# A change to a kernel

A Trainium2 kernel in Tile. Each change is traced through the code before it is run; then its result is given, and at the end why.

## The inputs

From the reference program:

~~~python
D_MODEL = 2048
BATCH = 1
SEQ = 256
DEPTH = 1
ATTN_WIDTH = D_MODEL // 2
CONV_WIDTH = D_MODEL - ATTN_WIDTH
HEAD_DIM = 128
N_HEADS = ATTN_WIDTH // HEAD_DIM
IN_COLS = 3 * ATTN_WIDTH + 2 * CONV_WIDTH
BLOCK = 256
TOP_BLOCKS = 3
Q_CHUNK = 16
CONV_K = 31
N_BUCKETS = 32
MAX_DISTANCE = 128
N_GROUPS = 4
EXPERTS_PER_GROUP = 8
N_EXPERTS = N_GROUPS * EXPERTS_PER_GROUP
EXPERT_TOP_K = 2
D_EXPERT = 256
PLE_DIM = 256
ALPHA = (2 * DEPTH) ** 0.25
BETA = (8 * DEPTH) ** -0.25
LN_EPS = 1e-5
kernel_name = "hymba_moba_conformer_hmoe_deepnorm"
_drawn_inputs = setup_inputs
def setup_inputs(seed: int = 0) -> dict:
    key = jax.random.key(seed)
    ks = jax.random.split(key, 24)
    f32 = jnp.float32
    nrm = lambda k, shape, s: jax.random.normal(k, shape, f32) * s
    return {
        "x": nrm(ks[0], (BATCH, SEQ, D_MODEL), 1.0),
        "p": nrm(ks[1], (DEPTH, BATCH, SEQ, PLE_DIM), 1.0),
        "w_in": nrm(ks[2], (DEPTH, D_MODEL, IN_COLS), D_MODEL ** -0.5),
        "conv_w": nrm(ks[3], (DEPTH, CONV_K, CONV_WIDTH), CONV_K ** -0.5),
        "conv_b": nrm(ks[4], (DEPTH, CONV_WIDTH), 0.02),
        "conv_ln_g": 1.0 + nrm(ks[5], (DEPTH, CONV_WIDTH), 0.02),
        "conv_ln_b": nrm(ks[6], (DEPTH, CONV_WIDTH), 0.02),
        "w_out": nrm(ks[7], (DEPTH, ATTN_WIDTH + CONV_WIDTH, D_MODEL), BETA * D_MODEL ** -0.5),
        "rel_bias": nrm(ks[8], (N_BUCKETS, N_HEADS), 0.5),
        "ln1_g": 1.0 + nrm(ks[9], (DEPTH, D_MODEL), 0.02),
        "ln1_b": nrm(ks[10], (DEPTH, D_MODEL), 0.02),
        "router_g_w": nrm(ks[11], (DEPTH, D_MODEL, N_GROUPS), D_MODEL ** -0.5),
        "router_g_b": nrm(ks[12], (DEPTH, N_GROUPS), 0.01),
        "router_e_w": nrm(ks[13], (DEPTH, D_MODEL, N_EXPERTS), D_MODEL ** -0.5),
        "router_e_b": nrm(ks[14], (DEPTH, N_EXPERTS), 0.01),
        "expert_w_gu": nrm(ks[15], (DEPTH, N_EXPERTS, D_MODEL, 2 * D_EXPERT), D_MODEL ** -0.5),
        "expert_w_down": nrm(ks[16], (DEPTH, N_EXPERTS, D_EXPERT, D_MODEL), BETA * D_EXPERT ** -0.5),
        "ln2_g": 1.0 + nrm(ks[17], (DEPTH, D_MODEL), 0.02),
        "ln2_b": nrm(ks[18], (DEPTH, D_MODEL), 0.02),
        "ple_w": nrm(ks[19], (DEPTH, PLE_DIM, D_MODEL), 0.5 * PLE_DIM ** -0.5),
        "ple_gate_w": nrm(ks[20], (DEPTH, D_MODEL, D_MODEL), D_MODEL ** -0.5),
    }
def setup_inputs(seed=0):
    import zlib
    import numpy as np
    out = dict(_drawn_inputs(seed))
    spreads = {}
    factors = {'conv_b': 3.532,
     'conv_ln_g': 6.003,
     'conv_ln_b': 5.896,
     'router_g_b': 6.491,
     'router_e_b': 5.383,
     'ln2_g': 2.909,
     'ln2_b': 2.928}
    for name, (base, spread) in spreads.items():
        noise = np.random.default_rng([zlib.crc32(name.encode()), seed]).standard_normal(out[name].shape)
        drawn = base * np.exp(spread * noise) if base else spread * noise
        out[name] = __import__('jax').numpy.asarray(drawn.astype(out[name].dtype))
    for name, factor in factors.items():
        out[name] = (out[name] * factor).astype(out[name].dtype)
    return out
~~~

## The kernel

This version passes the check below. Parts that the changes do not touch are left out, as marked.

~~~python
# ... lines 1 to 4 stand in the diff
from concourse import mybir
from concourse._compat import with_exitstack
F32 = mybir.dt.float32
F32R = mybir.dt.float32r
I32 = mybir.dt.int32
AF = mybir.ActivationFunctionType
ALU = mybir.AluOpType
AX = mybir.AxisListType
SP = mybir.EngineType.SP
P = 128
T = 256
NT = 2
D = 2048
KT = D // P
NH = 8
CT = 8
CONV_K = 31
NE = 32
EPG = 8
NG = 4
CH = 512
NCH = D // CH
NB = 32
# ... lines 28 to 37 stand in the diff
    nf = np.maximum(n, me).astype(np.float32)
    large = me + (np.log(nf / np.float32(me)) / np.log(128 / me) * (NB - me)).astype(np.int32)
    large = np.minimum(large, NB - 1)
    return np.where(n < me, n, large)
def _constants():
    cols, where = [], {}
    def put(name, a):
        full = np.zeros((P, a.shape[1]), np.float32)
        full[: a.shape[0]] = a
        where[name] = (sum(c.shape[1] for c in cols), a.shape[1])
# ... lines 48 to 56 stand in the diff
    put("iota", np.tile(np.arange(P), (P, 1)))
    put("descg", np.tile(NG - np.arange(NG), (P, 1)))
    put("desce", np.tile(NE - np.arange(NE), (P, 1)))
    e = np.arange(NE)
    st = np.isin(e, STATIC)
    kmul = np.where(st, 0, NE)
    kadd = np.where(st, -1 - e, NE - 1 - e)
    put("kmul", np.tile(kmul, (P, 1)))
    put("kadd", np.tile(kadd, (P, 1)))
# ... lines 66 to 71 stand in the diff
    oh[_t5_bucket(dist), i] = (dist >= 0)
    oh[NB] = dist < 0
# ... lines 74 to 111 stand in the diff
        return t
# ... lines 113 to 121 stand in the diff
        PE.matmul(o, lh, rh, start=start, stop=False)
        PE.matmul(o, lh, rl, start=False, stop=False)
        PE.matmul(o, ll, rh, start=False, stop=stop)
    def rstd_of(var, r, tmp):
        ACT.activation(r, var, AF.Sqrt, bias=epsc, scale=1.0)
        DVE.reciprocal(r, r)
        DVE.tensor_scalar(tmp, var, EPS, None, op0=ALU.add)
        DVE.tensor_tensor(tmp, tmp, r, op=ALU.mult)
        DVE.tensor_tensor(tmp, tmp, r, op=ALU.mult)
# ... lines 131 to 173 stand in the diff
                kt = hf * 8 + k
                a, b = X(kt)
                mm3(o, wh[:, k * P:(k + 1) * P], wl[:, k * P:(k + 1) * P], a, b, kt == 0, kt == KT - 1)
        return o
    ypad = CONV_K - 1
    yall = ap.tile([P, CT, T], F32, tag="yall", name="yall")
# ... lines 180 to 198 stand in the diff
                wh, wl = wsplit(w[:, hf * 1024:(hf + 1) * 1024], f"wsv{c}{g}{hf}")
                for k in range(2):
                    kt = g * 4 + hf * 2 + k
                    a, b = X(kt)
                    for t in range(NT):
                        ts_ = slice(t * P, (t + 1) * P)
                        rh, rl = wh[:, k * CH:(k + 1) * CH], wl[:, k * CH:(k + 1) * CH]
# ... lines 206 to 237 stand in the diff
        DVE.scalar_tensor_tensor(pr[:, 0:P], s[:, 0:P], SCALE, biasn[:, h, P:T], op0=ALU.mult, op1=ALU.add)
        DVE.scalar_tensor_tensor(pr[:, P:], s[:, P:P + T], SCALE, biasn[:, h], op0=ALU.mult, op1=ALU.add)
        nm = ap.tile([P, 2], F32, tag="nm", bufs=2, name=f"nm{h}")
        DVE.tensor_reduce(nm[:, 0:1], pr[:, 0:P], axis=AX.X, op=ALU.max, negate=True)
        DVE.tensor_reduce(nm[:, 1:2], pr[:, P:], axis=AX.X, op=ALU.max, negate=True)
        sm = ap.tile([P, 2], F32, tag="sm", bufs=2, name=f"sm{h}")
        ACT.activation(pr[:, 0:P], pr[:, 0:P], AF.Exp, bias=nm[:, 0:1], accum_out=sm[:, 0:1])
        ACT.activation(pr[:, P:], pr[:, P:], AF.Exp, bias=nm[:, 1:2], accum_out=sm[:, 1:2])
# ... lines 246 to 274 stand in the diff
                wh, wl = wsplit(w[:, hf * 1024:(hf + 1) * 1024], f"wso{c}{g}{hf}")
                for k in range(2):
                    kt = g * 4 + hf * 2 + k
                    first = gi == 0 and hf == 0 and k == 0
                    last = gi == 3 and hf == 1 and k == 1
                    for t in range(NT):
                        ts_ = slice(t * P, (t + 1) * P)
                        rh, rl = wh[:, k * CH:(k + 1) * CH], wl[:, k * CH:(k + 1) * CH]
                        mm3(o[t], mixh[kt][:, ts_], mixl[kt][:, ts_], rh, rl, first, last)
        for t in range(NT):
            cs = slice(c * CH, (c + 1) * CH)
# ... lines 286 to 331 stand in the diff
    DVE.tensor_copy(lg, lps)
    G_ = lg[:, :, 0:NG]
    E_ = lg[:, :, NG:]
    def rt(name, n, pool=None):
        return (pool or bp).tile([P, NT, n], F32, name=name)
    def bc(a, n):
        return a.to_broadcast([P, NT, n])
    def cb(name, n):
        return C(name).unsqueeze(1).to_broadcast([P, NT, n])
    def first_max(src, desc, n, name):
        m = rt(f"{name}m", 1)
        DVE.tensor_reduce(m, src, axis=AX.X, op=ALU.max)
        q = rt(f"{name}q", n)
        DVE.tensor_tensor(q, src, bc(m, n), op=ALU.is_equal)
        DVE.tensor_tensor(q, q, cb(desc, n), op=ALU.mult)
        mq = rt(f"{name}mq", 1)
        DVE.tensor_reduce(mq, q, axis=AX.X, op=ALU.max)
        oh = rt(f"{name}oh", n)
        DVE.tensor_tensor(oh, q, bc(mq, n), op=ALU.is_equal)
# ... lines 351 to 353 left out
    DVE.tensor_tensor(gd, G_, bc(gm, NG), op=ALU.subtract)
    ACT.activation(gd, gd, AF.Exp)
    pg_ = rt("pg_", 1)
    DVE.tensor_reduce(pg_, gd, axis=AX.X, op=ALU.add)
# ... lines 358 to 367 left out
    DVE.tensor_tensor(el2, el2, el, op=ALU.add)
    m2, oh2 = first_max(el2, "desce", NE, "f")
    rr = rt("rr", 1)
    DVE.tensor_tensor(rr, m2, m1, op=ALU.subtract)
    ACT.activation(rr, rr, AF.Exp)
    den = rt("den", 1)
    DVE.tensor_scalar(den, rr, 1.0, None, op0=ALU.add)
    DVE.tensor_tensor(den, den, pg_, op=ALU.mult)
# ... lines 376 to 378 left out
    DVE.tensor_tensor(c2, c1, rr, op=ALU.mult)
    Aas = rt("Aas", NE)
    DVE.tensor_tensor(Aas, oh1, oh2, op=ALU.add)
    comb = rt("comb", NE, rp)
    cmb2 = rt("cmb2", NE)
# ... lines 384 to 395 stand in the diff
    krow = bp.tile([NE, NE], F32, name="krow")
    DVE.tensor_tensor(krow, cnt[:NE, 0:NE], C("kmul")[:NE], op=ALU.mult)
    DVE.tensor_tensor(krow, krow, C("kadd")[:NE], op=ALU.add)
    kcol = bp.tile([NE, 1], F32, name="kcol")
    DVE.tensor_scalar(kcol, cnt[:NE, 64:65], C("kmulc")[:NE], C("kaddc")[:NE], op0=ALU.mult, op1=ALU.add)
    kgt = bp.tile([NE, NE], F32, name="kgt")
    DVE.tensor_scalar(kgt, krow, kcol, None, op0=ALU.is_gt)
    rank = bp.tile([NE, 1], F32, name="rank")
# ... lines 404 to 410 stand in the diff
    pm = rt("pm", NE)
# ... lines 412 to 424 stand in the diff
    sc = rp.tile([P, 2, NT, NE], F32, name="sc")
    DVE.tensor_copy(sc, srt)
    poss = sc[:, 0]
    combs = sc[:, 1]
    for t in range(NT):
# ... lines 430 to 510 stand in the diff
                for t in range(NT):
                    for hx in (hh, hl):
                        PE.matmul(xp[:, k].rearrange("p (b s) -> p b s", b=2),
                                  hx[t][:, kt * P:(kt + 1) * P], S[:, t, :, :P],
                                  start=i == 0, stop=i == 3)
                        i += 1
            xs = cp.tile([P, 2, T], F32, tag="XT", bufs=10, name=f"XT{name}{q}")
            if q % 2:
                ACT.copy(xs, xp)
# ... lines 520 to 630 stand in the diff
                        ts_ = slice(t * P, (t + 1) * P)
                        rh, rl = wh[:, k * CH:(k + 1) * CH], wl[:, k * CH:(k + 1) * CH]
                        mm3(o[t], h2h[:, kt, ts_], h2l[:, kt, ts_], rh, rl, kt == 0, kt == KT - 1)
# ... lines 634 to 642 stand in the diff
    a = {k: np.asarray(v) for k, v in i.items()}
    xx = a["x"][0]
    w = a["w_in"][0]
    d = {}
    d["xT"] = f(xx.T.reshape(2, 8, P, T).transpose(0, 2, 1, 3).reshape(2, P, D))
    d["x"] = f(xx)
    sm = np.zeros((P, _SN), np.float32)
    def put(name, v):
        o, n = _SW[name]
        sm[:v.shape[0], o:o + n] = v.reshape(v.shape[0], n)
    put("convw", a["conv_w"][0].T.reshape(CT, P, CONV_K).transpose(1, 0, 2))
# ... lines 654 to 656 left out
    rw = np.concatenate([a["router_g_w"][0], a["router_e_w"][0]], 1)
# ... lines 658 to 674 left out
def kernel(**inputs):
# ... lines 676 to 680 left out
    for name, a in _layout(inputs).items():
        arrays[f"in_{name}_dram"] = a
        args.append(nc.dram_tensor(f"in_{name}_dram", a.shape, mybir.dt.from_np(a.dtype), kind="ExternalInput").ap())
# ... lines 684 to 688 left out
~~~

## The check

Each version is built for the chip and then run in the instruction-level simulator with its race detector on. The run must end, and the outputs must be finite and agree with the reference within bounds. A version can fail by a data race, a semaphore race, a deadlock, NaN or inf, wrong values, a read of memory that it has not written, or a refusal by the build. The simulator fills memory that was never written with NaN and refuses most reads of bytes that still belong to an earlier tile. Tile gives a tile its slot at its first write; tiles of one tag take their slots in the order in which the code first writes them, while other ready work may be reordered; a deadlock over slots is found when the kernel is built.

## Change 1, to the kernel above

~~~diff
--- before.py
+++ after.py
@@ -1,4 +1,4 @@
-from contextlib import ExitStack
+from contextlib import ExitStack, contextmanager
 import numpy as np
 import concourse.bass as bass
 import concourse.tile as tile
@@ -28,10 +28,14 @@
 EPS = 1e-5
 ALPHA = 2.0 ** 0.25
 SCALE = P ** -0.5
-RING = 4
+RING = 6
 STATIC = (0,)
 N_DENSE = 3
-CAPS = {128: (3, 7), 64: (7, 15), 32: (15, 31)}
+BLOCKS = (((15, 32), (3, 128)), ((7, 64), (19, 32)), ((4, 128), (9, 64)),
+          ((23, 32), (5, 128)), ((11, 64), (6, 128)), ((13, 64), (27, 32)))
+SIDE_FROM, SIDE_EVERY = 6, 6
+CONV_LATE = 600
+CNORM_AT = 5
 def _t5_bucket(n):
     n = np.maximum(n, 0)
     me = NB // 2
@@ -48,9 +52,7 @@
         cols.append(full)
     p = np.arange(P)
     put("ident", np.eye(P))
-    put("anti", np.eye(P)[::-1])
     put("ones", np.ones((P, P)))
-    put("avg", np.full((P, P), 1.0 / (CT * P)))
     put("tri", (p[:, None] < p[None, :]).astype(np.float32))
     put("st64", (p[:, None] % 64 == np.arange(64)[None]).astype(np.float32))
     put("st32", (p[:, None] % 32 == np.arange(32)[None]).astype(np.float32))
@@ -66,6 +68,8 @@
     put("kmulc", kmul[:, None])
     put("kaddc", kadd[:, None])
     put("ecol", e[:, None])
+    put("anti", np.eye(P)[::-1])
+    put("avg", np.full((P, P), 1.0 / (CT * P)))
     i = np.arange(384)
     dist = 255 - i
     oh = np.zeros((NB + 1, 384), np.float32)
@@ -74,38 +78,50 @@
     put("bucket", oh)
     return np.concatenate(cols, 1).astype(np.float32), where
 _CONST, _CW = _constants()
-_SMALLS = (("convw", CT * CONV_K), ("convb", CT), ("clng", CT), ("clnb", CT),
-           ("rw", KT * 36), ("rb", 1), ("relb", NH), ("pT", 2 * T))
+_CE = _CW["anti"][0]
+_SMALLS = (("convw", CT * CONV_K), ("convb", CT), ("clng", CT), ("clnb", CT), ("relb", NH),
+           ("rw", KT * 36), ("rb", 1), ("pT", 2 * T))
 _SW, _o = {}, 0
 for _n, _s in _SMALLS:
     _SW[_n] = (_o, _s)
     _o += _s
 _SN = _o
+_SE = _SW["rw"][0]
 @with_exitstack
 def tile_trunk(ctx, tc, xT, x, smalls, consts, win_m, win_v, wout, lnrows,
                gu, dn, plew, wgate, out):
     nc = tc.nc
     PE, ACT, DVE, POOL = nc.tensor, nc.scalar, nc.vector, nc.gpsimd
+    @contextmanager
+    def later(off):
+        p = tc.cur_priority
+        tc.cur_priority = p + off
+        yield
+        tc.cur_priority = p
     base = ctx.enter_context(tc.tile_pool(name="base", bufs=1))
     ringp = ctx.enter_context(tc.tile_pool(name="ring", bufs=RING))
-    wsp = ctx.enter_context(tc.tile_pool(name="ws", bufs=2))
-    ps = ctx.enter_context(tc.tile_pool(name="ps", bufs=4, space=bass.MemoryType.PSUM))
+    ps = ctx.enter_context(tc.tile_pool(name="ps", bufs=1, space=bass.MemoryType.PSUM))
     dram = ctx.enter_context(tc.tile_pool(name="dram", bufs=1, space=bass.MemoryType.DRAM))
-    cst = base.tile([P, _CONST.shape[1]], F32, name="cst")
-    sml = base.tile([P, _SN], F32, name="sml")
+    rp = ctx.enter_context(tc.tile_pool(name="rp", bufs=1, side="right"))
+    NC1 = _CE
+    cst = base.tile([P, NC1], F32, name="cst")
     z = [base.tile([P, D], F32, name=f"z{t}") for t in range(NT)]
+    epsc = base.tile([P, 1], F32, name="epsc")
+    DVE.memset(epsc, EPS)
+    stM, stA, stB, stW = ExitStack(), ExitStack(), ExitStack(), ExitStack()
+    mp = stM.enter_context(tc.tile_pool(name="mp", bufs=1, side="right"))
+    wsp = stW.enter_context(tc.tile_pool(name="ws", bufs=2))
+    ap = stA.enter_context(tc.tile_pool(name="ap", bufs=1))
+    cst2 = ap.tile([P, _CONST.shape[1] - NC1], F32, name="cst2")
+    sml = ap.tile([P, _SE], F32, name="sml")
     def C(name):
         o, n = _CW[name]
-        return cst[:, o:o + n]
+        return cst[:, o:o + n] if o < NC1 else cst2[:, o - NC1:o - NC1 + n]
     def S_(name):
         o, n = _SW[name]
         return sml[:, o:o + n]
-    epsc = base.tile([P, 1], F32, name="epsc")
-    DVE.memset(epsc, EPS)
-    def acc(shape, name):
-        return ps.tile(shape, F32, tag="a", name=name)
-    def aux(shape, name):
-        return ps.tile(shape, F32, tag="b", name=name)
+    def pst(shape, name, tag):
+        return ps.tile(shape, F32, tag=tag, bufs={"g": 3, "d": 2, "x": 3}[tag], name=name)
     def load(src, name):
         t = ringp.tile([P, D], F32, tag="ring", name=name)
         nc.sync.dma_start(t, src)
@@ -113,9 +129,11 @@
     def split(src, h, l):
         ACT.copy(h, src)
         DVE.tensor_tensor(l, src, h.bitcast(F32), op=ALU.subtract)
-    def wsplit(src, name):
-        h = wsp.tile([P, D // 2], F32R, tag="wh", name=f"{name}h")
-        l = wsp.tile([P, D // 2], F32R, tag="wl", name=f"{name}l")
+    def wsplit(src, name, pool=None):
+        n = src.shape[-1]
+        pool = pool or wsp
+        h = pool.tile([P, n], F32R, tag="wh", bufs=2, name=f"{name}h")
+        l = pool.tile([P, n], F32R, tag="wl", bufs=2, name=f"{name}l")
         split(src, h, l)
         return h, l
     def mm3(o, lh, ll, rh, rl, start, stop):
@@ -131,43 +149,19 @@
         DVE.tensor_scalar(tmp, tmp, -0.5, 1.5, op0=ALU.mult, op1=ALU.add)
         DVE.tensor_tensor(r, r, tmp, op=ALU.mult)
     xstage = [load(xT[i], f"xT{i}") for i in range(2)]
-    nc.sync.dma_start(sml, smalls)
-    nc.sync.dma_start(cst, consts)
-    stB = ExitStack()
-    stM = ExitStack()
-    stA = ExitStack()
-    rp = ctx.enter_context(tc.tile_pool(name="rp", bufs=1, side="right"))
-    mp = stM.enter_context(tc.tile_pool(name="mp", bufs=1))
-    ap = stA.enter_context(tc.tile_pool(name="ap", bufs=1))
     xh = [ap.tile([P, 8, T], F32R, name=f"xh{i}") for i in range(2)]
     xl = [ap.tile([P, 8, T], F32R, name=f"xl{i}") for i in range(2)]
     for i in range(2):
-        split(xstage[i].rearrange("p (k t) -> p k t", k=8), xh[i], xl[i])
+        for q in range(4):
+            qs = slice(2 * q, 2 * q + 2)
+            split(xstage[i].rearrange("p (k t) -> p k t", k=8)[:, qs], xh[i][:, qs], xl[i][:, qs])
     def X(kt):
         return xh[kt // 8][:, kt % 8], xl[kt // 8][:, kt % 8]
     mixh = [mp.tile([P, T], F32R, name=f"mixh{i}") for i in range(KT)]
     mixl = [mp.tile([P, T], F32R, name=f"mixl{i}") for i in range(KT)]
-    relm = ap.tile([NB + 1, NH], F32, name="relm")
-    DVE.memset(relm, -1e30)
-    DVE.tensor_copy(relm[:NB], S_("relb")[:NB])
-    wps = aux([P, CH], "wps")
-    PE.matmul(wps[:NH, :384], relm, C("bucket")[:NB + 1], start=True, stop=True)
-    wsb = ap.tile([NH, 384], F32, name="wsb")
-    ACT.copy(wsb, wps[:NH, :384])
-    wdr = dram.tile([NH, 384], F32, name="wdr")
-    nc.gpsimd.dma_start(wdr, wsb)
-    hank = ap.tile([P, NH, T], F32, tag="yall", name="hank")
-    wap = wdr[:]
-    nc.gpsimd.dma_start(
-        hank, bass.AP(tensor=wap.tensor, offset=wap.offset, ap=[[1, P], [384, NH], [1, T]]))
-    biasn = ap.tile([P, NH, T], F32, name="biasn")
-    for i in range(4):
-        fp = aux([P, 2, T], f"flip{i}")
-        PE.matmul(fp, C("anti"), hank[:, 2 * i:2 * i + 2], start=True, stop=True)
-        ACT.copy(biasn[:, 2 * i:2 * i + 2], fp)
     def projT(m, name):
         w = load(win_m[m], f"w{name}")
-        o = acc([P, CH], f"p{name}")[:, :T]
+        o = pst([P, CH], f"p{name}", "g")[:, :T]
         for hf in range(2):
             wh, wl = wsplit(w[:, hf * 1024:(hf + 1) * 1024], f"ws{name}{hf}")
             for k in range(8):
@@ -180,19 +174,24 @@
     cw = S_("convw").rearrange("p (c k) -> p c k", c=CT)
     for c in range(CT):
         pa = projT(24 + c, f"a{c}")
+        if c == 0:
+            nc.sync.dma_start(sml, smalls[:, :_SE])
+            nc.sync.dma_start(cst, consts[:, :NC1])
+            nc.sync.dma_start(cst2, consts[:, NC1:])
         pg = projT(32 + c, f"g{c}")
-        u = ap.tile([P, ypad + T], F32, tag="u", bufs=4, name=f"u{c}")
+        u = ap.tile([P, ypad + T], F32, tag="u", bufs=CT, name=f"u{c}")
         sg = ap.tile([P, T], F32, tag="sg", bufs=2, name=f"sg{c}")
         POOL.memset(u[:, :ypad], 0.0)
         ACT.activation(sg, pg, AF.Sigmoid)
         DVE.tensor_tensor(u[:, ypad:], pa, sg, op=ALU.mult)
         y = yall[:, c]
-        DVE.tensor_scalar(y, u[:, 0:T], cw[:, c, 0:1], S_("convb")[:, c:c + 1], op0=ALU.mult, op1=ALU.add)
-        for k in range(1, CONV_K):
-            DVE.scalar_tensor_tensor(y, u[:, k:k + T], cw[:, c, k:k + 1], y, op0=ALU.mult, op1=ALU.add)
+        with later(CONV_LATE):
+            DVE.tensor_scalar(y, u[:, 0:T], cw[:, c, 0:1], S_("convb")[:, c:c + 1], op0=ALU.mult, op1=ALU.add)
+            for k in range(1, CONV_K):
+                DVE.scalar_tensor_tensor(y, u[:, k:k + T], cw[:, c, k:k + 1], y, op0=ALU.mult, op1=ALU.add)
     v = [ap.tile([P, NH * P], F32, name=f"v{t}") for t in range(NT)]
     for c in range(2):
-        o = [acc([P, CH], f"pv{c}{t}") for t in range(NT)]
+        o = [pst([P, CH], f"pv{c}{t}", "g") for t in range(NT)]
         for g in range(4):
             w = load(win_v[c, g], f"wv{c}{g}")
             for hf in range(2):
@@ -206,32 +205,53 @@
                         mm3(o[t], a[:, ts_], b[:, ts_], rh, rl, kt == 0, kt == KT - 1)
         for t in range(NT):
             ACT.copy(v[t][:, c * CH:(c + 1) * CH], o[t])
-    mean = aux([P, CH], "cmean")[:, :T]
-    for c in range(CT):
-        PE.matmul(mean, C("avg"), yall[:, c], start=c == 0, stop=c == CT - 1)
-    for c in range(CT):
-        DVE.tensor_tensor(yall[:, c], yall[:, c], mean, op=ALU.subtract)
-    cvar = aux([P, CH], "cvar")[:, :T]
-    for c in range(CT):
-        sq = ap.tile([P, T], F32, tag="sg", bufs=2, name=f"sq{c}")
-        ACT.activation(sq, yall[:, c], AF.Square)
-        PE.matmul(cvar, C("avg"), sq, start=c == 0, stop=c == CT - 1)
-    crs = ap.tile([P, T], F32, name="crs")
-    ctmp = ap.tile([P, T], F32, name="ctmp")
-    rstd_of(cvar, crs, ctmp)
-    for c in range(CT):
-        DVE.tensor_tensor(yall[:, c], yall[:, c], crs, op=ALU.mult)
-        cs = ap.tile([P, T], F32, tag="sg", bufs=2, name=f"cs{c}")
-        ACT.activation(cs, yall[:, c], AF.Silu, bias=S_("clnb")[:, c:c + 1], scale=S_("clng")[:, c:c + 1])
-        split(cs, mixh[NH + c], mixl[NH + c])
+    relm = ap.tile([NB + 1, NH], F32, name="relm")
+    DVE.memset(relm, -1e30)
+    DVE.tensor_copy(relm[:NB], S_("relb")[:NB])
+    wps = pst([P, CH], "wps", "x")
+    PE.matmul(wps[:NH, :384], relm, C("bucket")[:NB + 1], start=True, stop=True)
+    wsb = ap.tile([NH, 384], F32, name="wsb")
+    ACT.copy(wsb, wps[:NH, :384])
+    wdr = dram.tile([NH, 384], F32, name="wdr")
+    nc.gpsimd.dma_start(wdr, wsb)
+    hank = ap.tile([P, NH, T], F32, name="hank")
+    wap = wdr[:]
+    nc.gpsimd.dma_start(
+        hank, bass.AP(tensor=wap.tensor, offset=wap.offset, ap=[[1, P], [384, NH], [1, T]]))
+    for i in range(4):
+        fp = pst([P, 2, T], f"flip{i}", "x")
+        PE.matmul(fp, C("anti"), hank[:, 2 * i:2 * i + 2], start=True, stop=True)
+        ACT.copy(hank[:, 2 * i:2 * i + 2], fp)
+    biasn = hank
+    def conv_norm():
+        mean = pst([P, CH], "cmean", "x")[:, :T]
+        for c in range(CT):
+            PE.matmul(mean, C("avg"), yall[:, c], start=c == 0, stop=c == CT - 1)
+        for c in range(CT):
+            DVE.tensor_tensor(yall[:, c], yall[:, c], mean, op=ALU.subtract)
+        cvar = pst([P, CH], "cvar", "x")[:, :T]
+        for c in range(CT):
+            sq = ap.tile([P, T], F32, tag="sg", bufs=2, name=f"sq{c}")
+            ACT.activation(sq, yall[:, c], AF.Square)
+            PE.matmul(cvar, C("avg"), sq, start=c == 0, stop=c == CT - 1)
+        crs = ap.tile([P, T], F32, name="crs")
+        ctmp = ap.tile([P, T], F32, name="ctmp")
+        rstd_of(cvar, crs, ctmp)
+        for c in range(CT):
+            DVE.tensor_tensor(yall[:, c], yall[:, c], crs, op=ALU.mult)
+            cs = ap.tile([P, T], F32, tag="sg", bufs=2, name=f"cs{c}")
+            ACT.activation(cs, yall[:, c], AF.Silu, bias=S_("clnb")[:, c:c + 1], scale=S_("clng")[:, c:c + 1])
+            split(cs, mixh[NH + c], mixl[NH + c])
     for h in range(NH):
+        if h == CNORM_AT:
+            conv_norm()
         pq = projT(h, f"q{h}")
         pk = projT(NH + h, f"k{h}")
         qT = ap.tile([P, T], F32, tag="qT", bufs=2, name=f"qT{h}")
         kT = ap.tile([P, T], F32, tag="kT", bufs=2, name=f"kT{h}")
         ACT.copy(qT, pq)
         ACT.copy(kT, pk)
-        s = aux([P, CH], f"s{h}")
+        s = pst([P, CH], f"s{h}", "x")
         PE.matmul(s[:, 0:P], qT[:, 0:P], kT[:, 0:P], start=True, stop=True)
         PE.matmul(s[:, P:P + T], qT[:, P:T], kT, start=True, stop=True)
         pr = ap.tile([P, 3 * P], F32, tag="pr", bufs=2, name=f"pr{h}")
@@ -246,29 +266,37 @@
         DVE.reciprocal(sm, sm)
         DVE.tensor_scalar(pr[:, 0:P], pr[:, 0:P], sm[:, 0:1], None, op0=ALU.mult)
         DVE.tensor_scalar(pr[:, P:], pr[:, P:], sm[:, 1:2], None, op0=ALU.mult)
-        tp = aux([P, CH], f"tp{h}")
+        tp = pst([P, CH], f"tp{h}", "x")
         for i in range(3):
             PE.transpose(tp[:, i * P:(i + 1) * P], pr[:, i * P:(i + 1) * P], C("ident"))
         pt = ap.tile([P, 3 * P], F32, tag="pt", bufs=2, name=f"pt{h}")
         ACT.copy(pt, tp[:, :3 * P])
-        av = aux([P, CH], f"av{h}")[:, :T]
+        av = pst([P, CH], f"av{h}", "d")[:, :T]
         hs = slice(h * P, (h + 1) * P)
         PE.matmul(av, v[0][:, hs], pt[:, 0:T], start=True, stop=False)
         PE.matmul(av[:, P:], v[1][:, hs], pt[:, T:], start=False, stop=True)
         split(av, mixh[h], mixl[h])
     stA.close()
-    bp = stB.enter_context(tc.tile_pool(name="bp", bufs=1, side="right"))
+    bp = stB.enter_context(tc.tile_pool(name="bp", bufs=1))
+    rw = bp.tile([P, KT * 36 + 1], F32, name="rw")
+    o_ = _SW["rw"][0]
+    nc.sync.dma_start(rw, smalls[:, o_:o_ + KT * 36 + 1])
     for t in range(NT):
         nc.sync.dma_start(z[t], x[t * P:(t + 1) * P])
     lng = bp.tile([P, D], F32, name="lng")
     lnb = bp.tile([P, D], F32, name="lnb")
-    nc.scalar.dma_start(lng, lnrows[0:1].to_broadcast([P, D]))
-    nc.scalar.dma_start(lnb, lnrows[1:2].to_broadcast([P, D]))
+    nc.sync.dma_start(lng, lnrows[0:1].to_broadcast([P, D]))
+    nc.sync.dma_start(lnb, lnrows[1:2].to_broadcast([P, D]))
     st1 = [bp.tile([P, NCH, 6], F32, name=f"st1{t}") for t in range(NT)]
+    rwh = bp.tile([P, KT, P], F32R, name="rwh")
+    rwl = bp.tile([P, KT, P], F32R, name="rwl")
+    POOL.memset(rwh.bitcast(F32), 0.0)
+    POOL.memset(rwl.bitcast(F32), 0.0)
+    split(rw[:, :KT * 36].rearrange("p (k n) -> p k n", k=KT), rwh[:, :, :36], rwl[:, :, :36])
     def stats(zt, st, c):
         DVE.bn_stats(st[:, c], zt[:, c * CH:(c + 1) * CH])
     for c in range(NCH):
-        o = [acc([P, CH], f"po{c}{t}") for t in range(NT)]
+        o = [pst([P, CH], f"po{c}{t}", "g") for t in range(NT)]
         for gi, g in enumerate((2, 3, 0, 1)):
             w = load(wout[c, g], f"wo{c}{g}")
             for hf in range(2):
@@ -286,46 +314,41 @@
             DVE.scalar_tensor_tensor(z[t][:, cs], z[t][:, cs], ALPHA, o[t], op0=ALU.mult, op1=ALU.add)
             stats(z[t], st1[t], c)
     stM.close()
-    stH = ExitStack()
-    hp = stH.enter_context(tc.tile_pool(name="hp", bufs=1))
+    hTp_ = ExitStack()
+    hp = ctx.enter_context(tc.tile_pool(name="hp", bufs=1, side="right"))
     def norm_stats(st, pool, name):
         mv = pool.tile([P, 2], F32, name=f"mv{name}")
         DVE.bn_aggr(mv, st)
         r = pool.tile([P, 1], F32, name=f"r{name}")
         tmp = pool.tile([P, 1], F32, name=f"rt{name}")
         rstd_of(mv[:, 1:2], r, tmp)
-        return mv, r
-    def norm_chunk(zt, mv, r, g, b, c):
-        cs = slice(c * CH, (c + 1) * CH)
-        DVE.tensor_scalar(zt[:, cs], zt[:, cs], mv[:, 0:1], r, op0=ALU.subtract, op1=ALU.mult)
-        DVE.tensor_tensor(zt[:, cs], zt[:, cs], g[:, cs], op=ALU.mult)
-        DVE.tensor_tensor(zt[:, cs], zt[:, cs], b[:, cs], op=ALU.add)
+        nmr = pool.tile([P, 1], F32, name=f"nr{name}")
+        DVE.scalar_tensor_tensor(nmr, mv[:, 0:1], -1.0, r, op0=ALU.mult, op1=ALU.mult)
+        return nmr, r
+    def norm_transpose(zt, t, nmr, r, g, b, Th, Tl, name):
+        for c in range(NCH):
+            cs = slice(c * CH, (c + 1) * CH)
+            ACT.activation(zt[:, cs], zt[:, cs], AF.Identity, bias=nmr, scale=r)
+            DVE.tensor_tensor(zt[:, cs], zt[:, cs], g[:, cs], op=ALU.mult)
+            DVE.tensor_tensor(zt[:, cs], zt[:, cs], b[:, cs], op=ALU.add)
+            tp = pst([P, 4, P], f"tr{name}{t}{c}", "x")
+            for k in range(4):
+                kt = c * 4 + k
+                PE.transpose(tp[:, k], zt[:, kt * P:(kt + 1) * P], C("ident"))
+            split(tp, Th[:, c * 4:c * 4 + 4, t * P:(t + 1) * P], Tl[:, c * 4:c * 4 + 4, t * P:(t + 1) * P])
     hTh = hp.tile([P, KT, T], F32R, name="hTh")
     hTl = hp.tile([P, KT, T], F32R, name="hTl")
     hh = [hp.tile([P, D], F32R, name=f"hh{t}") for t in range(NT)]
     hl = [hp.tile([P, D], F32R, name=f"hl{t}") for t in range(NT)]
-    rwh = bp.tile([P, KT, P], F32R, name="rwh")
-    rwl = bp.tile([P, KT, P], F32R, name="rwl")
-    POOL.memset(rwh.bitcast(F32), 0.0)
-    POOL.memset(rwl.bitcast(F32), 0.0)
-    split(S_("rw").rearrange("p (k n) -> p k n", k=KT), rwh[:, :, :36], rwl[:, :, :36])
-    def norm_transpose(zt, t, mv, r, g, b, Th, Tl, name):
-        for c in range(NCH):
-            norm_chunk(zt, mv, r, g, b, c)
-            tp = aux([P, 4, P], f"tr{name}{t}{c}")
-            for k in range(4):
-                kt = c * 4 + k
-                PE.transpose(tp[:, k], zt[:, kt * P:(kt + 1) * P], C("ident"))
-            split(tp, Th[:, c * 4:c * 4 + 4, t * P:(t + 1) * P], Tl[:, c * 4:c * 4 + 4, t * P:(t + 1) * P])
     for t in range(NT):
-        mv, r = norm_stats(st1[t], bp, f"n1{t}")
-        norm_transpose(z[t], t, mv, r, lng, lnb, hTh, hTl, "h")
-    lgp = acc([P, CH], "lgp")[:, :T]
+        nmr, r = norm_stats(st1[t], bp, f"n1{t}")
+        norm_transpose(z[t], t, nmr, r, lng, lnb, hTh, hTl, "h")
+    lgp = pst([P, CH], "lgp", "g")[:, :T]
     for kt in range(KT):
         mm3(lgp, rwh[:, kt], rwl[:, kt], hTh[:, kt], hTl[:, kt], kt == 0, kt == KT - 1)
     lgT = bp.tile([36, T], F32, name="lgT")
-    ACT.activation(lgT, lgp[:36], AF.Identity, bias=S_("rb")[:36], scale=1.0)
-    lps = aux([P, NT, 36], "lps")
+    ACT.activation(lgT, lgp[:36], AF.Identity, bias=rw[:36, KT * 36:], scale=1.0)
+    lps = pst([P, NT, 36], "lps", "x")
     for t in range(NT):
         PE.transpose(lps[:, t], lgT[:, t * P:(t + 1) * P], C("ident")[:36, :36])
     lg = bp.tile([P, NT, 36], F32, name="lg")
@@ -384,12 +407,12 @@
     DVE.tensor_tensor(comb, oh1, bc(c1, NE), op=ALU.mult)
     DVE.tensor_tensor(cmb2, oh2, bc(c2, NE), op=ALU.mult)
     DVE.tensor_tensor(comb, comb, cmb2, op=ALU.add)
-    cnt = aux([P, CH], "cnt")
+    cnt = pst([P, CH], "cnt", "x")
     PE.matmul(cnt[:, 0:NE], C("ones"), Aas[:, 0], start=True, stop=False)
     PE.matmul(cnt[:, 0:NE], C("ones"), Aas[:, 1], start=False, stop=True)
     PE.matmul(cnt[:NE, 64:65], Aas[:, 0], C("ones")[:, 0:1], start=True, stop=False)
     PE.matmul(cnt[:NE, 64:65], Aas[:, 1], C("ones")[:, 0:1], start=False, stop=True)
-    pos = aux([P, NT, NE], "pos")
+    pos = pst([P, NT, NE], "pos", "x")
     PE.matmul(pos[:, 0], C("tri"), Aas[:, 0], start=True, stop=True)
     PE.matmul(pos[:, 1], C("ones"), Aas[:, 0], start=True, stop=False)
     PE.matmul(pos[:, 1], C("tri"), Aas[:, 1], start=False, stop=True)
@@ -404,7 +427,7 @@
     DVE.tensor_reduce(rank, kgt, axis=AX.X, op=ALU.add)
     perm = bp.tile([NE, NE], F32, name="perm")
     DVE.tensor_scalar(perm, C("iota")[:NE, :NE], rank, None, op0=ALU.is_equal)
-    ordp = aux([P, CH], "ordp")
+    ordp = pst([P, CH], "ordp", "x")
     PE.matmul(ordp[0:1, 0:NE], C("ecol")[:NE], perm, start=True, stop=True)
     order = rp.tile([1, NE], I32, name="order")
     DVE.tensor_copy(order, ordp[0:1, 0:NE])
@@ -412,13 +435,13 @@
     DVE.tensor_scalar(pm, pos, 1.0, None, op0=ALU.add)
     DVE.tensor_tensor(pm, pm, Aas, op=ALU.mult)
     DVE.tensor_scalar(pm, pm, -1.0, None, op0=ALU.add)
-    tps = aux([P, CH], "tps")
+    tps = pst([P, CH], "tps", "x")
     for t in range(NT):
         PE.transpose(tps[:NE, t * P:(t + 1) * P], pm[:, t], C("ident"))
         PE.transpose(tps[:NE, T + t * P:T + (t + 1) * P], comb[:, t], C("ident"))
     tsb = bp.tile([NE, 2 * T], F32, name="tsb")
     ACT.copy(tsb, tps[:NE])
-    srt = aux([P, 2, NT, NE], "srt")
+    srt = pst([P, 2, NT, NE], "srt", "x")
     for i in range(2):
         for t in range(NT):
             PE.matmul(srt[:, i, t], tsb[:, i * T + t * P:i * T + (t + 1) * P], perm, start=True, stop=True)
@@ -430,81 +453,95 @@
         split(z[t], hh[t], hl[t])
         ACT.mul(z[t], z[t], ALPHA)
     stB.close()
+    stW.close()
     stC = ExitStack()
     cp = stC.enter_context(tc.tile_pool(name="cp", bufs=1))
-    def expert_pieces(src):
+    def sources(src):
         kind, i = src
         if kind == "static":
-            e = i
-            gs = [gu[e, g] for g in range(4)]
-            ds_ = [dn[e, k] for k in range(2)]
+            gs = [gu[i, g] for g in range(4)]
+            ds_ = [dn[i, k] for k in range(2)]
         else:
             e = nc.values_load(order[0:1, i:i + 1], engines=[SP], min_val=0, max_val=NE - 1,
                                skip_runtime_bounds_check_because="an expert's index from a permutation")
             gs = [gu[bass.ds(e, 1), g].rearrange("o p f -> (o p) f") for g in range(4)]
             ds_ = [dn[bass.ds(e, 1), k].rearrange("o p f -> (o p) f") for k in range(2)]
-        name = f"{kind[0]}{i}"
-        g = [load(a, f"gu{name}_{n}") for n, a in enumerate(gs)]
-        d = [load(a, f"dn{name}_{n}") for n, a in enumerate(ds_)]
-        return name, g, d
+        return f"{kind[0]}{i}", gs, ds_
+    def activate(nat, w, name):
+        at = cp.tile([P, T], F32, tag="at", bufs=3, name=f"at{name}")
+        ACT.activation(at, nat[:, :T], AF.Silu)
+        DVE.scalar_tensor_tensor(at, at, w, nat[:, T:], op0=ALU.mult, op1=ALU.mult)
+        return at
     def dense(src, cw_):
-        name, gp, dp = expert_pieces(src)
-        F = [acc([P, CH], f"F{name}_{i}")[:, :T] for i in range(4)]
+        name, gs, ds_ = sources(src)
+        F = [pst([P, CH], f"F{name}_{t}", "g") for t in range(NT)]
         for g in range(4):
-            for hf in range(2):
-                wh, wl = wsplit(gp[g][:, hf * 1024:(hf + 1) * 1024], f"wsg{name}{g}{hf}")
-                for k in range(2):
-                    kt = g * 4 + hf * 2 + k
-                    for fb in range(4):
-                        cs = slice(k * CH + fb * P, k * CH + (fb + 1) * P)
-                        mm3(F[fb], wh[:, cs], wl[:, cs], hTh[:, kt], hTl[:, kt],
-                            kt == 0, kt == KT - 1)
-        sg = cp.tile([P, 2, T], F32, tag="dsg", name=f"dsg{name}")
-        for i in range(2):
-            ACT.activation(sg[:, i], F[i], AF.Silu)
-            DVE.tensor_tensor(sg[:, i], sg[:, i], F[2 + i], op=ALU.mult)
+            gp = load(gs[g], f"gu{name}{g}")
+            for k in range(4):
+                kt = g * 4 + k
+                wh, wl = wsplit(gp[:, k * CH:(k + 1) * CH], f"wsg{name}{kt}", cp)
+                for t in range(NT):
+                    ts_ = slice(t * P, (t + 1) * P)
+                    mm3(F[t], hTh[:, kt, ts_], hTl[:, kt, ts_], wh, wl, kt == 0, kt == KT - 1)
+            yield
         ah = cp.tile([P, 2, T], F32R, tag="dah", name=f"dah{name}")
         al = cp.tile([P, 2, T], F32R, tag="dal", name=f"dal{name}")
-        split(sg, ah, al)
-        for half in range(2):
-            w = [wsplit(dp[k][:, half * 1024:(half + 1) * 1024], f"wsd{name}{half}{k}") for k in range(2)]
-            for c2_ in range(2):
-                n = half * 2 + c2_
+        for t in range(NT):
+            at = activate(F[t], cw_(t), f"{name}{t}")
+            tp = pst([P, 2, P], f"dtp{name}{t}", "x")
+            for k in range(2):
+                PE.transpose(tp[:, k], at[:, k * P:(k + 1) * P], C("ident"))
+            split(tp, ah[:, :, t * P:(t + 1) * P], al[:, :, t * P:(t + 1) * P])
+        dp = [load(ds_[k], f"dn{name}{k}") for k in range(2)]
+        for n in range(NCH):
+            cs = slice(n * CH, (n + 1) * CH)
+            o = [pst([P, CH], f"do{name}{n}{t}", "d") for t in range(NT)]
+            for k in range(2):
+                wh, wl = wsplit(dp[k][:, cs], f"wsd{name}{n}{k}", cp)
                 for t in range(NT):
-                    o = aux([P, CH], f"do{name}{n}{t}")
                     ts_ = slice(t * P, (t + 1) * P)
-                    for k in range(2):
-                        cs = slice(c2_ * CH, (c2_ + 1) * CH)
-                        mm3(o, ah[:, k, ts_], al[:, k, ts_], w[k][0][:, cs], w[k][1][:, cs], k == 0, k == 1)
-                    zs = z[t][:, n * CH:(n + 1) * CH]
-                    DVE.scalar_tensor_tensor(zs, o, cw_(t), zs, op0=ALU.mult, op1=ALU.add)
-    def gather_block(r0, M, name):
-        G = P // M
-        W = (2 * G - 1) * M
-        S = cp.tile([P, NT, 2, 224], F32R, tag="S", bufs=2, name=f"S{name}")
-        Sw = cp.tile([P, NT, 2 * P], F32, tag="Sw", name=f"Sw{name}")
-        io = C("iota")[:, :M].unsqueeze(1)
-        for t in range(NT):
-            for b in range(2):
-                ra = r0 + b * G
+                    mm3(o[t], ah[:, k, ts_], al[:, k, ts_], wh, wl, k == 0, k == 1)
+            for t in range(NT):
+                DVE.tensor_tensor(z[t][:, cs], z[t][:, cs], o[t], op=ALU.add)
+            if n == 1:
+                yield
+        yield
+    def gather(blocks, name):
+        S = cp.tile([P, NT, 2, 224], F32R, tag="S", bufs=1, name=f"S{name}")
+        info = []
+        for b, (r0, M) in enumerate(blocks):
+            G = P // M
+            W = (2 * G - 1) * M
+            io = C("iota")[:, :M].unsqueeze(1).to_broadcast([P, G, M])
+            Sw = cp.tile([P, NT, P], F32, tag="Sw", name=f"Sw{name}{b}")
+            for t in range(NT):
                 DVE.tensor_tensor(
-                    S[:, t, b, :P].rearrange("p (g m) -> p g m", g=G),
-                    io.to_broadcast([P, G, M]),
-                    poss[:, t, ra:ra + G].unsqueeze(2).to_broadcast([P, G, M]), op=ALU.is_equal)
+                    S[:, t, b, :P].rearrange("p (g m) -> p g m", g=G), io,
+                    poss[:, t, r0:r0 + G].unsqueeze(2).to_broadcast([P, G, M]), op=ALU.is_equal)
                 if G > 1:
                     DVE.tensor_copy(S[:, t, b, P:W], S[:, t, b, :W - P].bitcast(F32))
                 DVE.tensor_tensor(
-                    Sw[:, t, b * P:(b + 1) * P].rearrange("p (g m) -> p g m", g=G),
+                    Sw[:, t].rearrange("p (g m) -> p g m", g=G),
                     S[:, t, b, :P].bitcast(F32).rearrange("p (g m) -> p g m", g=G),
-                    combs[:, t, ra:ra + G].unsqueeze(2).to_broadcast([P, G, M]), op=ALU.mult)
-        wp = aux([P, CH], f"wp{name}")[:, :T]
-        for t in range(NT):
-            PE.matmul(wp, C("ones"), Sw[:, t], start=t == 0, stop=t == 1)
-        wrow = cp.tile([P, T], F32, tag="wrow", bufs=2, name=f"wrow{name}")
-        ACT.copy(wrow, wp)
+                    combs[:, t, r0:r0 + G].unsqueeze(2).to_broadcast([P, G, M]), op=ALU.mult)
+            wp = pst([P, 2], f"wp{name}{b}", "x")
+            for t in range(NT):
+                PE.matmul(wp[:, 0:1], Sw[:, t], C("ones")[:, 0:1], start=t == 0, stop=t == 1)
+            w = cp.tile([P, 1], F32, tag="w", bufs=4, name=f"w{name}{b}")
+            ACT.copy(w, wp[:, 0:1])
+            tabs = []
+            for n in range(G):
+                tp = pst([P, CH], f"stp{name}{b}{n}", "x")[:, :T]
+                o = ((G - n) % G) * M
+                for t in range(NT):
+                    PE.transpose(tp[:, t * P:(t + 1) * P], S[:, t, b, o:o + P].bitcast(F32), C("ident"))
+                sct = cp.tile([P, T], F32R, tag="sct", bufs=8, name=f"sct{name}{b}{n}")
+                ACT.copy(sct, tp)
+                tabs.append(sct)
+            info.append((r0, M, w, tabs, f"{name}{b}"))
         XT = []
         for q in range(8):
-            xp = aux([P, 2, T], f"xp{name}{q}")
+            xp = pst([P, 2, T], f"xp{name}{q}", "x")
             for k in range(2):
                 kt = q * 2 + k
                 i = 0
@@ -520,111 +557,124 @@
             else:
                 DVE.tensor_copy(xs, xp)
             XT.append(xs)
-        return G, S, wrow, XT
-    def scatter_tables(S, b, G, M, name):
-        res = []
-        for n in range(G):
-            tp = aux([P, CH], f"stp{name}{n}")[:, :T]
-            o = ((G - n) % G) * M
+        return info, XT
+    def block(info, XT, b, before_down=None):
+        r0, M, w, tabs, name = info
+        G = P // M
+        st = {128: None, 64: "st64", 32: "st32"}[M]
+        srcs = [sources(("rank", r0 + e)) for e in range(G)]
+        nat = pst([P, CH], f"nat{name}", "g") if G > 1 else None
+        for e in range(G):
+            _, gs, _ = srcs[e]
+            s0 = b * P + e * M
+            pg = pst([P, CH], f"pg{name}{e}", "g")
+            for g in range(4):
+                gp = load(gs[g], f"gu{name}{e}{g}")
+                for k in range(4):
+                    kt = g * 4 + k
+                    j = kt % G
+                    PE.matmul(pg[j * M:(j + 1) * M], XT[kt // 2][:, kt % 2, s0:s0 + M],
+                              gp[:, k * CH:(k + 1) * CH],
+                              start=kt < G, stop=kt >= KT - G, tile_position=(0, j * M) if G > 1 else None)
+                yield
+            if G > 1:
+                pgs = cp.tile([P, CH], F32, tag="pgs", bufs=2, name=f"pgs{name}{e}")
+                ACT.copy(pgs, pg)
+                PE.matmul(nat[e * M:(e + 1) * M], C(st), pgs, start=True, stop=True,
+                          tile_position=(0, e * M))
+            else:
+                nat = pg
+        at = activate(nat, w, name)
+        tp = pst([P, 2, P], f"atp{name}", "x")
+        for k in range(2):
+            PE.transpose(tp[:, k], at[:, k * P:(k + 1) * P], C("ident"))
+        aT = cp.tile([P, 2, P], F32, tag="aT", bufs=2, name=f"aT{name}")
+        DVE.tensor_copy(aT, tp)
+        if before_down:
+            before_down()
+        Yh = [cp.tile([P, CH], F32R, tag="Yh", bufs=4, name=f"Yh{name}{n}") for n in range(NCH)]
+        Yl = [cp.tile([P, CH], F32R, tag="Yl", bufs=4, name=f"Yl{name}{n}") for n in range(NCH)]
+        for e in range(G):
+            _, _, ds_ = srcs[e]
+            dp = [load(ds_[k], f"dn{name}{e}{k}") for k in range(2)]
+            for q in range(4 // G):
+                dps = pst([P, CH], f"dp{name}{e}{q}", "d")
+                for k in range(2):
+                    for n in range(q * G, (q + 1) * G):
+                        j = (n + e) % G
+                        PE.matmul(dps[j * M:(j + 1) * M], aT[:, k, e * M:(e + 1) * M],
+                                  dp[k][:, n * CH:(n + 1) * CH],
+                                  start=k == 0, stop=k == 1, tile_position=(0, j * M) if G > 1 else None)
+                for n in range(q * G, (q + 1) * G):
+                    j = (n + e) % G
+                    js = slice(j * M, (j + 1) * M)
+                    split(dps[js], Yh[n][js], Yl[n][js])
+            yield
+            yield
+        for n in range(NCH):
             for t in range(NT):
-                PE.transpose(tp[:, t * P:(t + 1) * P], S[:, t, b, o:o + P].bitcast(F32), C("ident"))
-            sct = cp.tile([P, T], F32R, tag="sct", bufs=5, name=f"sct{name}{n}")
-            ACT.copy(sct, tp)
-            res.append(sct)
-        return res
-    def routed(src, M, eb, slot0, XT, wrow, Yh, Yl):
-        G = P // M
-        name, gp, dp = expert_pieces(src)
-        st = {128: C("ident"), 64: C("st64"), 32: C("st32")}[M]
-        pg = acc([P, CH], f"pg{name}")
-        for kt in range(KT):
-            j = kt % G
-            PE.matmul(pg[j * M:(j + 1) * M], XT[kt // 2][:, kt % 2, slot0:slot0 + M],
-                      gp[kt // 4][:, (kt % 4) * CH:(kt % 4 + 1) * CH],
-                      start=kt < G, stop=kt >= KT - G, tile_position=(0, j * M) if G > 1 else None)
-        pgs = cp.tile([P, CH], F32, tag="pgs", bufs=2, name=f"pgs{name}")
-        ACT.copy(pgs, pg)
-        F = aux([P, 4, M], f"F{name}")
-        for b in range(4):
-            PE.matmul(F[:, b], pgs[:, b * P:(b + 1) * P], st, start=True, stop=True)
-        at = cp.tile([P, 2, M], F32, tag="at", bufs=2, name=f"at{name}")
-        ACT.activation(at, F[:, 0:2], AF.Silu)
-        DVE.tensor_tensor(at, at, F[:, 2:4], op=ALU.mult)
-        DVE.tensor_tensor(at, at, wrow[:, slot0:slot0 + M].unsqueeze(1).to_broadcast([P, 2, M]), op=ALU.mult)
-        for q in range(4 // G):
-            dps = acc([P, CH], f"dp{name}{q}")
-            for k in range(2):
-                for n in range(q * G, (q + 1) * G):
-                    j = (n + eb) % G
-                    PE.matmul(dps[j * M:(j + 1) * M], at[:, k], dp[k][:, n * CH:(n + 1) * CH],
-                              start=k == 0, stop=k == 1, tile_position=(0, j * M) if G > 1 else None)
-            for n in range(q * G, (q + 1) * G):
-                j = (n + eb) % G
-                js = slice(j * M, (j + 1) * M)
-                split(dps[js], Yh[n][js], Yl[n][js])
-    def group(r0, M, interleave=()):
-        name = f"{M}_{r0}"
-        G, S, wrow, XT = gather_block(r0, M, name)
-        il = list(interleave)
-        for b in range(2):
-            tabs = scatter_tables(S, b, G, M, f"{name}{b}")
-            Yh = [cp.tile([P, CH], F32R, tag="Yh", bufs=4, name=f"Yh{name}{b}{n}") for n in range(NCH)]
-            Yl = [cp.tile([P, CH], F32R, tag="Yl", bufs=4, name=f"Yl{name}{b}{n}") for n in range(NCH)]
-            for eb in range(G):
-                routed(("rank", r0 + b * G + eb), M, eb, b * P + eb * M, XT, wrow, Yh, Yl)
-                if il:
-                    il.pop(0)()
-            for n in range(NCH):
-                for t in range(NT):
-                    o = aux([P, CH], f"so{name}{b}{n}{t}")
-                    ts_ = slice(t * P, (t + 1) * P)
-                    sct = tabs[n % G]
-                    PE.matmul(o, sct[:, ts_], Yh[n], start=True, stop=False)
-                    PE.matmul(o, sct[:, ts_], Yl[n], start=False, stop=True)
-                    zs = z[t][:, n * CH:(n + 1) * CH]
-                    DVE.tensor_tensor(zs, zs, o, op=ALU.add)
+                o = pst([P, CH], f"so{name}{n}{t}", "x")
+                ts_ = slice(t * P, (t + 1) * P)
+                sct = tabs[n % G]
+                PE.matmul(o, sct[:, ts_], Yh[n], start=True, stop=False)
+                PE.matmul(o, sct[:, ts_], Yl[n], start=False, stop=True)
+                zs = z[t][:, n * CH:(n + 1) * CH]
+                DVE.tensor_tensor(zs, zs, o, op=ALU.add)
+    def main_stream():
+        nxt = [gather(BLOCKS[0], "p0")]
+        for i in range(len(BLOCKS)):
+            info, XT = nxt[0]
+            def ahead(i=i):
+                if i + 1 < len(BLOCKS):
+                    nxt[0] = gather(BLOCKS[i + 1], f"p{i + 1}")
+            yield from block(info[0], XT, 0)
+            yield from block(info[1], XT, 1, ahead)
+    def side_stream():
+        for r in range(N_DENSE):
+            yield from dense(("rank", r), lambda t, r=r: combs[:, t, r:r + 1])
     for e in STATIC:
-        dense(("static", e), lambda t, e=e: comb[:, t, e:e + 1])
-    def rdense(r):
-        return lambda: dense(("rank", r), lambda t: combs[:, t, r:r + 1])
-    nop = lambda: None
-    group(15, 32, [nop, rdense(0), nop, nop, rdense(1)])
-    group(3, 128)
-    group(7, 64, [nop, rdense(2)])
-    group(5, 128)
-    group(11, 64)
-    group(23, 32)
+        for _ in dense(("static", e), lambda t, e=e: comb[:, t, e:e + 1]):
+            pass
+    side = side_stream()
+    for i, _ in enumerate(main_stream()):
+        if i >= SIDE_FROM and (i - SIDE_FROM) % SIDE_EVERY == SIDE_EVERY - 1:
+            next(side, None)
+    for _ in side:
+        pass
     stC.close()
-    stH.close()
     stD = ExitStack()
     dp_ = stD.enter_context(tc.tile_pool(name="dp", bufs=1))
     g2 = dp_.tile([P, D], F32, name="g2")
     b2 = dp_.tile([P, D], F32, name="b2")
-    nc.scalar.dma_start(g2, lnrows[2:3].to_broadcast([P, D]))
-    nc.scalar.dma_start(b2, lnrows[3:4].to_broadcast([P, D]))
-    h2h = dp_.tile([P, KT, T], F32R, name="h2h")
-    h2l = dp_.tile([P, KT, T], F32R, name="h2l")
+    pT = dp_.tile([P, 2, T], F32, name="pT")
+    o_ = _SW["pT"][0]
+    nc.sync.dma_start(pT, smalls[:, o_:o_ + 2 * T].rearrange("p (k t) -> p k t", k=2))
+    nc.sync.dma_start(g2, lnrows[2:3].to_broadcast([P, D]))
+    nc.sync.dma_start(b2, lnrows[3:4].to_broadcast([P, D]))
+    h2h, h2l = hTh, hTl
     st2 = [dp_.tile([P, NCH, 6], F32, name=f"st2{t}") for t in range(NT)]
-    pw = [dp_.tile([P, D], F32, name=f"pw{k}") for k in range(2)]
-    for k in range(2):
-        nc.sync.dma_start(pw[k], plew[k])
+    pw = [load(plew[k], f"pw{k}") for k in range(2)]
+    ple = [dp_.tile([P, D], F32, name=f"ple{t}") for t in range(NT)]
+    with later(300):
+        for c in range(NCH):
+            cs = slice(c * CH, (c + 1) * CH)
+            for t in range(NT):
+                pl = pst([P, CH], f"pl{c}{t}", "x")
+                for k in range(2):
+                    PE.matmul(pl, pT[:, k, t * P:(t + 1) * P], pw[k][:, cs], start=k == 0, stop=k == 1)
+                ACT.copy(ple[t][:, cs], pl)
     for t in range(NT):
         for c in range(NCH):
             stats(z[t], st2[t], c)
-        mv, r = norm_stats(st2[t], dp_, f"n2{t}")
-        norm_transpose(z[t], t, mv, r, g2, b2, h2h, h2l, "H")
-    pT = S_("pT").rearrange("p (k t) -> p k t", k=2)
+        nmr, r = norm_stats(st2[t], dp_, f"n2{t}")
+        norm_transpose(z[t], t, nmr, r, g2, b2, h2h, h2l, "H")
     for c in range(NCH):
         cs = slice(c * CH, (c + 1) * CH)
-        pl = [aux([P, CH], f"pl{c}{t}") for t in range(NT)]
-        for t in range(NT):
-            for k in range(2):
-                PE.matmul(pl[t], pT[:, k, t * P:(t + 1) * P], pw[k][:, cs], start=k == 0, stop=k == 1)
-        o = [acc([P, CH], f"pe{c}{t}") for t in range(NT)]
+        o = [pst([P, CH], f"pe{c}{t}", "g") for t in range(NT)]
         for g in range(4):
             w = load(wgate[c, g], f"wg{c}{g}")
             for hf in range(2):
-                wh, wl = wsplit(w[:, hf * 1024:(hf + 1) * 1024], f"wse{c}{g}{hf}")
+                wh, wl = wsplit(w[:, hf * 1024:(hf + 1) * 1024], f"wse{c}{g}{hf}", dp_)
                 for k in range(2):
                     kt = g * 4 + hf * 2 + k
                     for t in range(NT):
@@ -634,9 +684,9 @@
         for t in range(NT):
             sg = dp_.tile([P, CH], F32, tag="osg", bufs=4, name=f"osg{c}{t}")
             ACT.activation(sg, o[t], AF.Sigmoid)
-            DVE.tensor_tensor(sg, sg, pl[t], op=ALU.mult)
+            DVE.tensor_tensor(sg, sg, ple[t][:, cs], op=ALU.mult)
             DVE.tensor_tensor(sg, sg, z[t][:, cs], op=ALU.add)
-            nc.scalar.dma_start(out[t * P:(t + 1) * P, cs], sg)
+            nc.sync.dma_start(out[t * P:(t + 1) * P, cs], sg)
     stD.close()
 def _layout(i):
     f = lambda a: np.ascontiguousarray(np.asarray(a))
~~~

### Trace

1. The hunks, in order.
   - Constants: `RING = 6`, `BLOCKS`, `SIDE_FROM, SIDE_EVERY = 6, 6`, `CONV_LATE`. `anti` and `avg` move behind `ecol`, so `_CE` splits the table. `_SE` splits `smalls` before `rw`.
   - Pools: PSUM tags become `g` (3), `d` (2), `x` (3). `rp` and `mp` are on the right; `ws` and `ap` on the left with `cst2` and `sml`.
   - `wsplit` takes a pool and a width; the x split goes in quarters; the loads of `sml`, `cst`, `cst2` move after `pa` of c = 0.
   - Convolution: `u` has 8 buffers and the taps are traced under `later(600)`. The bias table moves below v and is flipped in place in `hank`. `conv_norm` is traced at h = 5.
   - `bp` is on the left with `rw`; `hp` is on the right; the norm uses an Identity activation with `nmr`.
   - Experts: `dense` becomes a generator with two F tiles of tag `g`; `gather`, `block`, `main_stream` and `side_stream` replace `group` and `routed`.
   - Tail: `h2h, h2l = hTh, hTl`, `pw` comes from the ring, `ple` is kept in SBUF, and stores go on sync.

2. Are the constants still found? Before `anti` stand ident 128, ones 128, tri 128, st64 64, st32 32, iota 128, descg 4, desce 32, kmul 32, kadd 32, kmulc 1, kaddc 1, ecol 1: 711 columns. `anti`, `avg` and `bucket` (128 + 128 + 384 = 640) fall in `cst2`, whose users are all traced before `stA.close()`. `sml` holds 248 + 8 + 8 + 8 + 8 = 280 columns, ending before `rw`. `rw` takes 577 columns, the last being `rb`, read as `rw[:36, KT * 36:]`. All names have a writer traced before their reader.

3. Space.
   - The first phase, per partition: ring 48 KiB, base about 19, ws 16, mp 32, rp about 0.9. `ap` is 2.5 + 1.1 + x 32 + yall 8 + u 9 + sg 2 + v 8 + relm/wsb 1.6 + hank 8 + crs/ctmp 2 + qT/kT 4 + pr/pt 6, about 84. The total is near 200 KiB against about 208.
   - The expert phase: 48 + 19 + rp 0.9 + hp 64 + cp about 70 (XT 20, Yh/Yl 16, wh/wl 8, sct 8, others), near 202 KiB. Both fit by more than 5 KiB.
   - Left pools close as ap, then bp, then ws, then cp: last in, first out. On the right, mp closes before hp opens. PSUM is 3 + 2 + 3 = 8 banks, the exact count.

4. Does the in-place flip damage `hank`? Each matmul reads `hank[:, 2i:2i+2]` into PSUM, and ACT.copy then writes the same slice. The copy depends on the matmul through `fp`. Closed.

5. Are the delayed convolution taps safe? `u` has CT = 8 buffers, one per c, so no projection needs the taps to finish. `conv_norm` reads `yall`, whose writers are tracked. Priority changes only the order among ready work.

6. Operands: `activate` reads nat twice but as one tensor input from PSUM (`nat[:, T:]`), with `at` in SBUF. The `wp` product is [P, 1]. POOL touches only SBUF. `nat[e*M:(e+1)*M]` with column tile e·M matches its output partition.

7. Now tag `g` in the expert phase. `nat = pst([P, CH], f"nat{name}", "g") if G > 1 else None` gives a tile that is first written at `PE.matmul(nat[e * M:(e + 1) * M], C(st), pgs, ...)` for e = 0, and lives until `at = activate(nat, w, name)` after e = 3. With G > 1, each `pg` is first written by its g = 0 matmuls and freed by `ACT.copy(pgs, pg)`. Alone, main needs at most two of three slots. The static dense before it is drained completely and frees F.

8. Where does the side stream enter? Its `next` is called for i with `(i - 6) % 6 == 5`: i = 11, 17, 23, 29, 35 and so on. The first block is (15, 32), G = 4. The yields are e = 0: i 0–3; e = 1: 4–7; e = 2: 8–11; e = 3: 12–15; then two yields per expert of the down part, so 16 and 17 belong to down expert 0.

9. At i = 11 the code has written pg0, nat, pg1, pg2 (complete, its copy traced just after). The side stream traces `F` for rank 0, t = 0 and 1, with gate/up load g = 0. The order of first writes in tag `g` is therefore pg0, nat, pg1, pg2, F0, F1, pg3. F0 takes the free third slot. Can F1 get one? nat, pg2 and F0 are live, but the copy of pg2 to `pgs` depends on nothing later, so it can be reordered ahead and pg2 frees its slot. F1 takes it. Now the three slots hold nat, F0, F1.

10. pg3 needs a slot. Who frees one?
    - nat: its last writer is the e = 3 matmul, which reads `pgs` copied from pg3. It cannot end before pg3 is written.
    - F0 and F1: read by `activate(F[t], ...)`, only after kt = 15, hence after ring loads g = 1, 2, 3 of the dense expert, traced at i = 17, 23, 29.
    So pg3 depends on those dense loads getting ring slots.

11. Could the dense loads overtake? Ring tiles are first written in code order. After dense load g = 0 come:
    - i = 12–15: four `gu` loads of e = 3;
    - before i = 16: `dp = [load(ds_[k], ...) for k in range(2)]` for expert 0, two loads;
    - no code with a load between i = 16 and 17;
    - i = 17: dense load g = 1.
    That is 4 + 2 = 6 loads in between, and `RING = 6`.

12. Does any of the six free its slot? The four `gu` tiles are read only by matmuls into pg3, which has no slot. The two `dn` tiles are read by matmuls with `aT`, which comes from `at`, which comes from nat, which waits for pg3. All six ring slots stay held, even with dense g = 0 already consumed and freed. Dense load g = 1 is the seventh and waits for a ring slot. The cycle is pg3 → a `g` slot → F's last read → dense load 1 → a ring slot → the matmuls into pg3. Holding pg2 instead blocks F1 and only makes matters tighter.

13. Does priority reordering break it? `later` is not used here, and a different order among ready instructions does not change the order of first writes in `ring` or `g`. F1 precedes pg3 in code, so pg3 cannot take F1's slot ahead of it.

14. Remaining places. XT has 10 buffers for 8 tiles; the gather ahead is traced after the second block's gate/up reads, so its tiles free. `sct` peaks at few of its 8. `h2h` reuses `hTh` with tracked reads. `pw` uses two ring slots and is read only by the ple matmuls, traced before the gate loads. Nothing there fails earlier.

15. Weighing: spaces, names and operands close, and no data fault was found. The slot cycle over `g` and `ring` at the first side step does not depend on timing. The forecast is a deadlock found while the kernel is built.

Verdict before the run: it deadlocks (chance of passing: 4 in 100).

### Result

The version deadlocked.

~~~text
DeadlockException: Deadlock detected!
Tile Swp11_4698 (needed by I-4701, InstTensorTensor from kernel.py::523) is waiting for a slot of tag 'Sw' of pool 'cp' (bufs=1); all of that tag's slots are held by Swp10_4676.
Tile Sp2_5419 (needed by I-5421, InstTensorTensor from kernel.py::518) is waiting for a slot of tag 'S' of pool 'cp' (bufs=1); all of that tag's slots are held by Sp1_4675.
Tile pgp003_4395 (needed by I-4398, InstMatmult from kernel.py::576) is waiting for a slot of tag 'g' of pool 'ps' (bufs=3); all of that tag's slots are held by Fr0_0_4348, Fr0_1_4349, natp00_4263.
Tile gur01_4460 (needed by I-4461, InstDMACopy from kernel.py::127) is waiting for a slot of tag 'ring' of pool 'ring' (bufs=6); all of that tag's slots are held by dnp0000_4439, dnp0001_4441, gup0030_4396, gup0031_4402, gup0032_4408, gup0033_4414.
If the tiles on a line above must be live at the same time, raise bufs= for their tag or give some of them another tag.
  line 735, in kernel: with _tile.TileContext(nc) as tc:
~~~

## Trying a fix

Steps 9 to 12 found it: pgp003 waits for tag 'g' (bufs=3), held by Fr0_0, Fr0_1 and natp00, while gur01 waits behind dnp0000, dnp0001 and gup0030 to gup0033 (bufs=6). The accumulated nat can leave 'g'; 'x' suits, since its other tiles are transient.

~~~diff
--- before.py
+++ after.py
@@ -564,5 +564,5 @@
         st = {128: None, 64: "st64", 32: "st32"}[M]
         srcs = [sources(("rank", r0 + e)) for e in range(G)]
-        nat = pst([P, CH], f"nat{name}", "g") if G > 1 else None
+        nat = pst([P, CH], f"nat{name}", "x") if G > 1 else None
         for e in range(G):
             _, gs, _ = srcs[e]
~~~

Tag g then holds at most F0, F1 and one pg, so pg3 gets a slot, the gu tiles drain and dense load 1 follows. In x, nat leaves two slots; dtp needs one at a time, and atp comes after nat's last write. PSUM stays at 8 banks. The sct peak is 7 of 8. Sw and S waits look like consequences. The remaining risk is wrong values or a race in parts that the deadlock hid. Chance of passing: 86 in 100.

The patched version passed the check.

The patched version passed, though it was not run on a chip. The patch cures the fault: `pg` keeps a `g` slot beside both `F` tiles, and the interleaving stays whole. It gives up one of three `x` slots while `nat` lives in blocks with G > 1. "The accumulated nat" is inexact: each product into `nat` has `start=True, stop=True` and fills its own rows. Tag `d` is a less roomy place, since the dense down part takes both of its slots.

## Why change 1 failed

Tiles of one tag are first written in code order, as the check's own description says, and a slot is freed only after its tile's last use. Before the change `dense` ran whole between two `routed` calls, so every `F` tile was read before the next `pg`. The assembled product `F` of `routed` stood in tag `b`, and nothing of `routed` was held in tag `a` across `dense`, since each `routed` call also ran whole.

On a chip. The build stops while the instructions are being ordered, so no program exists and nothing reaches a chip.

The trace in hindsight. The forecast was right, for the right cause. Steps 9 to 12 decided it, and they hold.

Step 14 is false where it says "`sct` peaks at few of its 8". Gather `p0` alone makes 4 + 1 = 5 tables. When `p1` is gathered ahead, one table of `p01` is still live beside 2 + 4 = 6 new ones, so the peak is 7. The patched version passes with that peak.

The result bears out step 13: reordering of ready work did not break the cycle.

To carry over. When a second stream of work is interleaved into one that already holds tiles, add up the tiles of each tag held by both across the switch, and the next tile of that tag that must be written before any of them can be freed. If the tag has too few slots for that, count, in code order, the loads between the two streams' steps whose readers wait for that next tile, and compare them with the ring's slots.
